# A change to a kernel

A Trainium2 kernel in Tile. Each change is traced through the code before it is run; then its result is given, and at the end why.

## The inputs

From the reference program:

~~~python
D_MODEL = 1024
BATCH = 1
SEQ = 2048
DEPTH = 1
DEC_BATCH = 8
DEC_SEQ = 16
PAST_LEN = 512
CHUNK = 64
SGU_CHUNK = 128
SB_BLOCK = 128
MIX_WIDTH = D_MODEL
SGU_WIDTH = MIX_WIDTH // 2
SGU_HEADS = 4
SGU_HEAD_DIM = SGU_WIDTH // SGU_HEADS
SB_WIDTH = MIX_WIDTH - SGU_WIDTH
SB_HEADS = 8
SB_HEAD_DIM = SB_WIDTH // SB_HEADS
D_FF = ((8 * D_MODEL // 3 + 127) // 128) * 128
CONV_WIDTH = 3
IN_WIDTH = 2 * SGU_WIDTH + 3 * SB_WIDTH
EPS = 1e-6
kernel_name = "hybrid_sgu_stickbreak_convffn_step"
_drawn_inputs = setup_inputs
def setup_inputs(seed: int = 0) -> dict:
    key = jax.random.key(seed)
    ks = jax.random.split(key, 24)
    n = lambda i, shape, s=1.0: jax.random.normal(ks[i], shape, jnp.float32) * s
    gain = lambda i, width: 1.0 + n(i, (DEPTH, width), 0.1)
    return {
        "x_prompt": n(0, (BATCH, SEQ, D_MODEL)),
        "x_sample": n(1, (DEC_BATCH, DEC_SEQ, D_MODEL)),
        "cache_sb_k": n(2, (DEPTH, DEC_BATCH, PAST_LEN, SB_HEADS, SB_HEAD_DIM)),
        "cache_sb_v": n(3, (DEPTH, DEC_BATCH, PAST_LEN, SB_HEADS, SB_HEAD_DIM)),
        "cache_ffn_conv": n(4, (DEPTH, DEC_BATCH, CONV_WIDTH - 1, 2 * D_FF)),
        "w_in": n(5, (DEPTH, D_MODEL, IN_WIDTH), D_MODEL ** -0.5),
        "g_pre_mix": gain(6, D_MODEL),
        "ln_v_g": gain(7, SGU_WIDTH),
        "ln_v_b": n(8, (DEPTH, SGU_WIDTH), 0.01),
        "w_spatial": n(9, (DEPTH, SGU_HEADS, SGU_CHUNK, SGU_CHUNK), SGU_CHUNK ** -0.5),
        "b_spatial": 1.0 + n(10, (DEPTH, SGU_HEADS, SGU_CHUNK), 0.1),
        "g_out_a": gain(11, SGU_WIDTH),
        "g_out_b": gain(12, SB_WIDTH),
        "w_out": n(13, (DEPTH, MIX_WIDTH, D_MODEL), MIX_WIDTH ** -0.5),
        "g_post_mix": gain(14, D_MODEL),
        "g_pre_ffn": gain(15, D_MODEL),
        "w_up": n(16, (DEPTH, D_MODEL, 2 * D_FF), D_MODEL ** -0.5),
        "conv_w": n(17, (DEPTH, CONV_WIDTH, 2 * D_FF), CONV_WIDTH ** -0.5),
        "conv_b": n(18, (DEPTH, 2 * D_FF), 0.01),
        "w_down": n(19, (DEPTH, D_FF, D_MODEL), D_FF ** -0.5),
        "g_post_ffn": gain(20, D_MODEL),
    }
def setup_inputs(seed=0):
    import zlib
    import numpy as np
    out = dict(_drawn_inputs(seed))
    spreads = {}
    factors = {'ln_v_b': 5.926, 'conv_b': 6.788}
    for name, (base, spread) in spreads.items():
        noise = np.random.default_rng([zlib.crc32(name.encode()), seed]).standard_normal(out[name].shape)
        drawn = base * np.exp(spread * noise) if base else spread * noise
        out[name] = __import__('jax').numpy.asarray(drawn.astype(out[name].dtype))
    for name, factor in factors.items():
        out[name] = (out[name] * factor).astype(out[name].dtype)
    return out
~~~

## The kernel

This version passes the check below. Parts that the changes do not touch are left out, as marked.

~~~python
from contextlib import ExitStack
import concourse.bass as bass
import concourse.tile as tile
from concourse import mybir
from concourse._compat import with_exitstack
F32 = mybir.dt.float32
F32R = mybir.dt.float32r
AF = mybir.ActivationFunctionType
ALU = mybir.AluOpType
PSUM = bass.MemoryType.PSUM
DRAM = bass.MemoryType.DRAM
P = 128
D = 1024
KD = D // P
SEQ = 2048
NSAMP = 128
NB, NS = 8, 16
TOK = SEQ + NSAMP
NTT = TOK // P
SGW = 512
HEADS, HD = 8, 64
PAST = 512
DFF = 2816
NF = DFF // P
# ... lines 25 to 31 stand in the diff
C_GPM, C_GOM, C_GPF, C_GOF = 0, 8, 16, 24
C_GA, C_GB = 32, 36
C_CW = 40
C_CB = C_CW + 3 * 2 * NF
C_N = C_CB + 2 * NF
@with_exitstack
def hybrid_kernel(ctx: ExitStack, tc: tile.TileContext, a: dict):
    nc = tc.nc
    dma = nc.sync.dma_start
    loaded = []
    def load(out, in_):
        with ExitStack() as c:
            if loaded:
                c.enter_context(tc.issue_after(loaded[-1]))
            loaded.append(dma(out, in_).ins)
    cpool = ctx.enter_context(tc.tile_pool(name="const", bufs=1, reuse_waits="tile"))
    dpool = ctx.enter_context(tc.tile_pool(name="dram", bufs=1, space=DRAM))
    ident = cpool.tile([P, P], F32, name="ident")
    ones = cpool.tile([P, P], F32, name="ones")
    mhalf = cpool.tile([P, 8], F32, name="mhalf")
    cvec = cpool.tile([P, C_N], F32, name="cvec")
# ... lines 53 to 56 left out
    nc.vector.tensor_copy(onesr, ones)
    masks = cpool.tile([P, NS], F32, name="masks")
    warm = cpool.tile([P, 1], F32, name="warm")
# ... lines 60 to 65 stand in the diff
            for i, (c0, c1) in enumerate(zip(cuts, cuts[1:])):
                sh = list(shape)
                sh[axis] = c1 - c0
                self.t.append(dpool.tile(sh, dt, name=f"{name}{i}").bitcast(F32))
        def parts(self, c0, c1):
            out = []
            for t, b0, b1 in zip(self.t, self.cuts, self.cuts[1:]):
                lo, hi = max(b0, c0), min(b1, c1)
                if lo < hi:
                    ix = [slice(None)] * self.axis + [slice(lo - b0, hi - b0)]
                    out.append((t[tuple(ix)], lo - c0, hi - c0))
            return out
    LATE = [0, PIECES[-1][0], TOK]
# ... lines 79 to 85 stand in the diff
    chains = []
    def tick():
        for g in list(chains):
            if next(g, StopIteration) is StopIteration:
                chains.remove(g)
    def finish():
        while chains:
            tick()
    def store(out, in_, then=None, wait=1):
        def chain():
            for _ in range(wait):
                yield
            stores.append(dma(out, in_).ins)
            if then is not None:
                stored.add(then)
        chains.append(chain())
    stored, stores = set(), []
    def drive(jobs, ready=(), more=()):
        more, nxt = list(more), []
# ... lines 105 to 116 left out
    def split(pool, src, shape, tag, bufs=None):
        hi = pool.tile(shape, F32R, tag=tag + "hi", name=tag + "hi", bufs=bufs)
        lo = pool.tile(shape, F32R, tag=tag + "lo", name=tag + "lo", bufs=bufs)
# ... lines 120 to 122 left out
    def weights(src, keep=None, out=None):
        wpool = wpools[-1]
        n = src.shape[1]
        wr = wpool.tile([P, KD, P], F32, tag="wr", name="wr", bufs=2)[:, :n]
# ... lines 127 to 129 left out
        hi, lo = out
# ... lines 131 to 143 left out
    def rstd_chain(pool, pspool, key, acc, n, width, shared=None, w=None):
# ... lines 145 to 148 left out
        out = pspool.tile([P, 512], F32, tag="st" + key, name="rb", bufs=1)
# ... lines 150 to 163 left out
        parts = 2 if w else 1
# ... lines 165 to 182 left out
        acc = pool.tile([P, 182], F32, tag="sqa" + key, name="sqa", bufs=1)
        for k0 in range(0, nk, 4):
# ... lines 185 to 187 left out
        return (yield from rstd_chain(pool, pspool, key, acc, n, width, w=182))[1]
    def sq_step(pool, key, acc, src, first, n, eng=None):
        if first:
            nc.scalar.activation(acc[:, :n], src, AF.Square)
        else:
            sq = pool.tile([P, TAIL if key == "y" else 384], F32, tag="sq1" + key, name="sq1", bufs=2)
            nc.scalar.activation(sq[:, :n], src, AF.Square)
            (eng or nc.gpsimd).tensor_tensor(out=acc[:, :n], in0=acc[:, :n], in1=sq[:, :n], op=ALU.add)
    held = set()
    def lock(key):
        while key in held:
            yield
        held.add(key)
    def mm3(ps, whi, wlo, ahi, alo, start, stop):
        nc.tensor.matmul(ps, lhsT=whi, rhs=ahi, start=start, stop=False)
        nc.tensor.matmul(ps, lhsT=whi, rhs=alo, start=False, stop=False)
        nc.tensor.matmul(ps, lhsT=wlo, rhs=ahi, start=False, stop=stop)
    kqs = ExitStack()
    kq, first = [], {}
    def open_kq():
        kq.append(kqs.enter_context(tc.tile_pool(name="p2k", bufs=1, reuse_waits="tile", side="right")))
    def load_keys(t, h, part):
        src, o0, o1 = k_s[h // 2].parts(NSAMP, TOK)[part]
        for hl in range(2):
            load(t.bitcast(F32)[hl * 64:hl * 64 + 64, o0:o1], src[hl, (h % 2) * 64:(h % 2 + 1) * 64])
# ... lines 213 to 221 stand in the diff
                    src[:, (h % 2) * 64:(h % 2 + 1) * 64].rearrange("j p n -> p j n"))
        return t
    with ExitStack() as c1:
        one = c1.enter_context(tc.tile_pool(name="p1c", bufs=1, reuse_waits="tile"))
        two = c1.enter_context(tc.tile_pool(name="p1b", bufs=2, reuse_waits="tile"))
        gat = c1.enter_context(tc.tile_pool(name="p1g", bufs=2, reuse_waits="tile"))
        prep = ExitStack()
        pre = prep.enter_context(tc.tile_pool(name="p1x", bufs=3, reuse_waits="tile", side="right"))
        wpools.append(c1.enter_context(tc.tile_pool(name="w1", bufs=2, reuse_waits="tile")))
        late = c1.enter_context(tc.tile_pool(name="p1l", bufs=2, reuse_waits="tile"))
        ps1 = c1.enter_context(tc.tile_pool(name="p1ps", bufs=6, space=PSUM, reuse_waits="tile"))
        ps1s = c1.enter_context(tc.tile_pool(name="p1st", bufs=1, space=PSUM, reuse_waits="tile"))
        def prep_chain(pc, H):
# ... lines 235 to 239 left out
            for k0 in range(0, KD, 4):
# ... lines 241 to 250 left out
                        yield
                sq_sum(pre, "p", acc, x[:, :, :n], k0 == 0, n)
                yield
# ... lines 254 to 282 stand in the diff
                        yield
                    fn()
                if len(H) < 4:
                    chains.append(chain())
                else:
                    fn()
            def feature(fw, evac):
                def run(w):
                    whi, wlo = w
                    ps = ps1.tile([P, 512], F32, tag="ps", name="psf")[:, :n]
                    for k in range(KD):
                        mm3(ps, whi[:, k], wlo[:, k], H[0][:, k, :n], H[1][:, k, :n], k == 0, k == KD - 1)
                        if k == 3:
                            tick()
                    evac(ps)
                return (lambda: weights(a["win_f"][fw])), run
            def token(which, evac):
                pss = []
                def fetch(k):
                    wk = gat.tile([P, 512], F32, tag="wk", name="wk", bufs=3)
                    load(wk, a["win_t"][which, k])
                    return split(gat, wk, [P, 512], "wk", bufs=3)
                def run(k, w):
                    whi, wlo = w
                    if k == 0:
                        pss.extend(ps1.tile([P, 512], F32, tag="ps", name="pst") for _ in range(ntile))
                    for i in range(ntile):
                        hi, lo = H[0][:, k, i * P:(i + 1) * P], H[1][:, k, i * P:(i + 1) * P]
                        nc.tensor.matmul(pss[i], lhsT=hi, rhs=whi, start=(k == 0), stop=False)
                        nc.tensor.matmul(pss[i], lhsT=hi, rhs=wlo, start=False, stop=False)
                        nc.tensor.matmul(pss[i], lhsT=lo, rhs=whi, start=False, stop=(k == KD - 1))
                    if k == KD - 1:
# ... lines 315 to 330 stand in the diff
                    bst = two.tile([P, 6], F32, tag="bst", name="bst")
                    nc.vector.bn_stats(out=bst, in_=vt)
# ... lines 333 to 336 left out
                    rs = two.tile([P, 1], F32, tag="rs", name="rs")
                    nc.gpsimd.tensor_tensor(out=rs, in0=ve, in1=mhalf[:, 0:1], op=ALU.pow)
                    yield
                    nc.vector.tensor_scalar(out=vt, in0=vt, scalar1=bag[:, 0:1], scalar2=rs[:, 0:1],
                                            op0=ALU.subtract, op1=ALU.mult)
# ... lines 342 to 349 stand in the diff
                vt = gat.tile([P, 512], F32, tag="vt", name="vt")
# ... lines 351 to 388 stand in the diff
                thl = late.tile([P, 2, 384], F32R, tag="thl", name="thl", bufs=3)[:, :, :n]
                if isq:
# ... lines 391 to 397 left out
                store((q_s if isq else k_s)[f].parts(c0, c0 + n)[0][0].rearrange("h p n -> p h n"),
                      thl.bitcast(F32), (ft, pi))
                if c0 == 0:
# ... lines 401 to 412 stand in the diff
        for pi in range(len(PIECES)):
            Hn = [] if pi + 1 < len(PIECES) else None
            jobs += piece_jobs(pi, H, Hn)
            if Hn is not None:
                H = Hn
        def early():
            while len(H) < 4:
                yield
            prep.close()
            open_kq()
            for g in (1, 0):
                first["K", g] = key_tile(g)
# ... lines 425 to 432 stand in the diff
            yield
            yield
# ... lines 435 to 442 stand in the diff
            tick()
        dma(ident, a["ident"])
        chains.append(load_consts())
# ... lines 446 to 556 stand in the diff
                if ("K", g) not in shared:
# ... lines 558 to 626 stand in the diff
        s0, n0, n1 = FBLK[fb]
        subs = [(o, min(182, n0 + n1 - o)) for o in range(0, n0 + n1, 182)]
# ... lines 629 to 641 left out
        nxt = fetch_x1(*subs[0])
# ... lines 643 to 659 left out
    ypool = ctx.enter_context(tc.tile_pool(name="y", bufs=1, reuse_waits="tile", side="right"))
    h2 = []
    with ExitStack() as c3:
        ains = [c3.enter_context(tc.tile_pool(name=f"p3a{i}", bufs=1, reuse_waits="tile")) for i in range(2)]
        two = c3.enter_context(tc.tile_pool(name="p3b", bufs=2, reuse_waits="tile"))
        ps3 = c3.enter_context(tc.tile_pool(name="p3ps", bufs=5, space=PSUM, reuse_waits="tile"))
        ps3s = c3.enter_context(tc.tile_pool(name="p3st", bufs=1, space=PSUM, reuse_waits="tile"))
        def mix_prep_chain(pi, A):
# ... lines 668 to 672 left out
            ob = []
            for f0, f1, pool in ((0, 3, ains[0]), (3, 4, two)):
                t = pool.tile([P, f1 - f0, 384], F32, tag="obr", name="ob", bufs=1)
                ob += [t[:, f, :n] for f in range(f1 - f0)]
# ... lines 677 to 683 stand in the diff
                sq_step(two, "x", acc, ob[f], f == 0, n, nc.vector)
            yield
# ... lines 686 to 697 left out
            def fetch(k):
                t = two.tile([P, 2, 384], F32, tag="x", name="x", bufs=3)
                (load if k < 6 else dma)(t[:, :, :n], a["xT"][:, k:k + 2, c0:c0 + n])
                x.append(t)
# ... lines 702 to 749 left out
                    st["sum"] = two.tile([P, 384], F32, tag="sumx", name="sumx")
# ... lines 751 to 753 left out
                ps = ps3.tile([P, 512], F32, tag="ps", name="psm")
# ... lines 755 to 777 left out
        jobs = []
# ... lines 779 to 784 left out
    with ExitStack() as c4:
        two = c4.enter_context(tc.tile_pool(name="p4b", bufs=2, reuse_waits="tile"))
        one = c4.enter_context(tc.tile_pool(name="p4c", bufs=1, reuse_waits="tile"))
        psu = c4.enter_context(tc.tile_pool(name="p4u", bufs=2, space=PSUM, reuse_waits="tile"))
        psd = c4.enter_context(tc.tile_pool(name="p4d", bufs=2, space=PSUM, reuse_waits="tile"))
# ... lines 790 to 794 left out
        NT = 726
        def block_jobs(fb, h2, h2n):
# ... lines 797 to 804 left out
                ps = psu.tile([P, 1024], F32, tag="pu", name="pu")
# ... lines 806 to 845 left out
            def down(f0, G, m, parts, w):
                dhi, dlo = w
                if f0 == 0 and m == 0:
                    st["acc"] = one.tile([P, KD, NT], F32, tag="acc", name="acc")
                acc = st["acc"]
                last = f0 + G == NF
                CS = [slice(0, 362), slice(362, NT)]
                if last and h2n is None:
                    CS = [slice(0, TAIL), slice(TAIL, NT)]
# ... lines 855 to 871 left out
                            st["sum", pi] = one.tile([P, TAIL], F32, tag=f"sumy{pi}", name="sumy")
# ... lines 873 to 878 left out
                def fetch():
                    if pi == 0:
                        if m == 0:
                            st["keep"] = hpool.tile([P, KD, 728], F32R, tag="hlo", name="wl").rearrange(
                                "p k n -> p (k n)")
                        n = G * P
                        out = None
                        if (m + 1) * 2 * n <= KD * 728:
                            out = [st["keep"][:, (2 * m + i) * n:(2 * m + i + 1) * n].rearrange(
                                "p (i n) -> p i n", i=G) for i in range(2)]
                        st["w", m] = weights(a["wdown"][m][:, f0:f0 + G], out=out)
                    return st["w", m]
# ... lines 891 to 907 left out
            def y_chain(acc, c, pi, ssum):
# ... lines 909 to 915 left out
                for k in range(KD):
                    o = acc[:, k, c]
                    xr = two.tile([P, 364], F32, tag="xr", name="xr", bufs=4)
# ... lines 919 to 924 left out
                    for (lo, gc, ln) in parts:
                        (nc.gpsimd if k % 2 else nc.vector).tensor_tensor(
                            out=xr[:, lo:lo + ln], in0=xr[:, lo:lo + ln], in1=o[:, lo:lo + ln], op=ALU.add)
                        store(a["o_yT"][k, :, gc:gc + ln], xr[:, lo:lo + ln], wait=0)
# ... lines 929 to 963 left out
        jobs = []
# ... lines 965 to 972 left out
def _layout(inputs):
# ... lines 974 to 978 left out
    def tiles(w):
        k, m = w.shape
        return w.reshape(k // P, P, m // P, P).transpose(2, 1, 0, 3)
    o = {}
# ... lines 983 to 989 stand in the diff
    o["wdown"] = tiles(i["w_down"][0])
    o["cvec"] = np.concatenate(
        [cols(i[n][0]) for n in ("g_pre_mix", "g_post_mix", "g_pre_ffn", "g_post_ffn", "g_out_a", "g_out_b")]
# ... lines 993 to 999 stand in the diff
    o["hist"] = i["cache_ffn_conv"][0].transpose(2, 0, 1).reshape(2 * NF, P, NB, 2).transpose(1, 0, 2, 3)
    o["ident"] = np.eye(P, dtype=f32)
# ... lines 1002 to 1020 left out
    kk = r["o_kT"].T
    v = r["o_v"]
    c = np.ascontiguousarray
    cs = r["o_cs"].transpose(2, 3, 1, 0).reshape(1, NB, 2, 2 * DFF)
# ... lines 1025 to 1029 left out
~~~

## The check

Each version is built for the chip and then run in the instruction-level simulator with its race detector on. The run must end, and the outputs must be finite and agree with the reference within bounds. A version can fail by a data race, a semaphore race, a deadlock, NaN or inf, wrong values, a read of memory that it has not written, or a refusal by the build. The simulator fills memory that was never written with NaN and refuses most reads of bytes that still belong to an earlier tile. Tile gives a tile its slot at its first write; tiles of one tag take their slots in the order in which the code first writes them, while other ready work may be reordered; a deadlock over slots is found when the kernel is built.

## Change 1, to the kernel above

~~~diff
--- before.py
+++ after.py
@@ -25,7 +25,7 @@
 EPS = 1e-6
 PIECES = [(0, 384), (384, 384), (768, 384), (1152, 384), (1536, 384), (1920, 256)]
 FBLK = [(0, 362, 364), (722, 364, 364), (1448, 364, 364)]
-ORDER = [0, 8, 9, 1, 10, 2, 11, 3, 12, 4, 13, 5, 14, 6, 15, 7]
+PAIRS = [0, 4, 1, 5, 2, 6, 3, 7]
 FGROUPS = [5, 5, 4, 4, 4]
 NPART = 2
 TAIL = 470
@@ -60,6 +60,7 @@
     nc.scalar.activation(warm, mhalf[:, 0:1], AF.Gelu_apprx_tanh)
     qs = cpool.tile([P, 2, 4, NSAMP], F32R, name="qs")
     ks = cpool.tile([P, 2, 4, NSAMP], F32R, name="ks")
+    rall = cpool.tile([P, NTT], F32, name="rall")
     class Scratch:
         def __init__(self, name, shape, axis, cuts, dt=F32):
             self.axis, self.cuts, self.t = axis, cuts, []
@@ -79,7 +80,8 @@
     q_s = [Scratch(f"q_s{f}_", [2, P, TOK], 2, LATE, F32R) for f in range(4)]
     k_s = [Scratch(f"k_s{f}_", [2, P, TOK], 2, LATE, F32R) for f in range(4)]
     v_s = Scratch("v_s", [TOK, 512], 0, LATE)
-    na_s = dpool.tile([2, 4, P, TOK], F32R, name="na_s")
+    va_s = Scratch("va_s", [TOK, 512], 0, LATE)
+    na_s = Scratch("na_s", [2, 4, P, TOK], 3, [p[0] for p in PIECES] + [TOK], F32R)
     ob_s = Scratch("ob_s", [4, P, TOK], 2, [0, NSAMP] + [NSAMP + c * 512 for c in range(1, 5)])
     x1_s = Scratch("x1_s", [KD, P, TOK], 2, [0, 768, 1536, TOK])
     wpools = []
@@ -213,9 +215,9 @@
     def key_tile(h):
         slot = 2 if h == HEADS - 1 else h % 3
         return kq[slot // 2].tile([P, SEQ], F32R, tag=f"K{slot}", name="K2", bufs=1)
-    def load_queries(h, c):
-        t = kq[0].tile([P, 2, 512], F32R, tag="Q", name="Q", bufs=4)
-        for src, o0, o1 in q_s[h // 2].parts(NSAMP + c * 512, NSAMP + (c + 1) * 512):
+    def load_queries(h, pr):
+        t = kq[0].tile([P, 2, 256], F32R, tag="Q", name="Q", bufs=5)
+        for src, o0, o1 in q_s[h // 2].parts(NSAMP + pr * 256, NSAMP + (pr + 1) * 256):
             for hl in range(2):
                 rows = slice(hl * 64, hl * 64 + 64)
                 load(t.bitcast(F32)[rows, :, o0:o1],
@@ -254,29 +256,18 @@
             r, rp = yield from rstd_chain(late, ps1s, "p", acc, n, D, w=384)
             rb = late.tile([P, 384], F32, tag="rb", name="rb")
             nc.vector.tensor_copy(rb[:, :n], rp[:, :n])
+            nc.vector.tensor_copy(rall[:, c0 // P:(c0 + n) // P], r[:, :n // P])
             H += [r, rb]
         lng = one.tile([P, 2, 512], F32, name="lng")
-        bsp = one.tile([P, 2, 4, P], F32, name="bsp")
-        wst = one.tile([P, 2, 4, P], F32, name="wst")
         def load_consts():
             yield
             dma(lng, a["ln"])
-            dma(bsp, a["bsp"])
-            nc.gpsimd.memset(wst, 0.0)
-            dma(wst[:, 1], a["wst"])
-            for b in range(NB):
-                dma(wst[b * NS:(b + 1) * NS, 0, :, b * NS:(b + 1) * NS], a["wst"][0:NS, :, 0:NS])
-            for i in range(2):
-                nc.gpsimd.affine_select(out=wst[:, i], in_=wst[:, i], pattern=[[0, 4], [1, P]],
-                                        compare_op=ALU.is_ge, fill=0.0, base=0, channel_multiplier=-1)
             yield
             dma(masks, a["masks"])
         def piece_jobs(pi, H, Hn):
             c0, n = PIECES[pi]
             ntile = n // P
             jobs = []
-            us_ = []
-            va = []
             def when_ready(fn):
                 def chain():
                     while len(H) < 4:
@@ -315,16 +306,10 @@
                         for i in range(ntile):
                             evac(i, pss[i])
                 return [(lambda k=k: fetch(k), lambda w, k=k: run(k, w)) for k in range(KD)]
-            def evac_u(f, ps):
-                if f == 0:
-                    us_.append(gat.tile([P, 4, 384], F32, tag="u", name="u"))
-                u = us_[0]
-                nc.vector.tensor_tensor(out=u[:, f, :n], in0=ps, in1=H[3][:, :n], op=ALU.mult)
-                nc.scalar.activation(u[:, f, :n], u[:, f, :n], AF.Gelu_apprx_tanh)
             def evac_va(i, ps):
                 vt = gat.tile([P, 512], F32, tag="va", name="va", bufs=4)
                 nc.scalar.activation(vt, ps, AF.Gelu_apprx_tanh, scale=H[2][:, i:i + 1])
-                va.append(vt)
+                r0 = c0 + i * P
                 def chain():
                     for _ in range(i):
                         yield
@@ -342,8 +327,9 @@
                     nc.vector.tensor_tensor(out=vt, in0=vt, in1=lng[:, 0], op=ALU.mult)
                     yield
                     nc.vector.tensor_tensor(out=vt, in0=vt, in1=lng[:, 1], op=ALU.add)
-                    if c0 + i * P == 0:
+                    if r0 == 0:
                         dma(a["o_sgv"], vt)
+                    store(va_s.parts(r0, r0 + P)[0][0], vt)
                 chains.append(chain())
             def evac_v(i, ps):
                 r0 = c0 + i * P
@@ -351,38 +337,6 @@
                 nc.scalar.activation(vt, ps, AF.Copy, scale=H[2][:, i:i + 1])
                 store(a["o_v"][r0:r0 + P], vt)
                 store(v_s.parts(r0, r0 + P)[0][0], vt)
-                if i == ntile - 1:
-                    chains.append(gate_chain())
-            def gate_chain():
-                u = us_[0]
-                for i in range(ntile):
-                    ps = ps1.tile([P, 4, P], F32, tag="ps", name="psg")
-                    kind = 0 if c0 + i * P == 0 else 1
-                    for h in range(4):
-                        nc.tensor.matmul(ps[:, h], lhsT=va[i][:, h * P:(h + 1) * P], rhs=wst[:, kind, h],
-                                         start=True, stop=True)
-                    mx = two.tile([P, 4, P], F32, tag="mx", name="mx", bufs=1)
-                    nc.vector.tensor_tensor(out=mx, in0=ps, in1=bsp[:, kind], op=ALU.add)
-                    us = u[:, :, i * P:(i + 1) * P]
-                    nc.vector.tensor_tensor(out=us, in0=us, in1=mx, op=ALU.mult)
-                yield
-                acc = two.tile([P, 384], F32, tag="sumg", name="sumg", bufs=1)
-                for f in range(4):
-                    sq_step(two, "g", acc, u[:, f, :n], f == 0, n, nc.vector)
-                yield
-                yield
-                ra = (yield from rstd_chain(two, ps1s, "g", acc, n, SGW, w=384))[1]
-                for f in range(4):
-                    nhl = late.tile([P, 2, 384], F32R, tag="thl", name="nhl", bufs=3)[:, :, :n]
-                    nc.vector.scalar_tensor_tensor(out=u[:, f, :n], in0=u[:, f, :n],
-                                                   scalar=cvec[:, C_GA + f:C_GA + f + 1], in1=ra[:, :n],
-                                                   op0=ALU.mult, op1=ALU.mult)
-                    nc.scalar.copy(nhl[:, 0], u[:, f, :n])
-                    nc.vector.tensor_tensor(out=nhl[:, 1], in0=u[:, f, :n], in1=nhl[:, 0].bitcast(F32),
-                                            op=ALU.subtract)
-                    store(na_s.bitcast(F32)[:, f, :, c0:c0 + n].rearrange("h p n -> p h n"), nhl.bitcast(F32))
-                    if f == 1:
-                        yield
             def evac_qk(ft, ps):
                 isq, f = ft < 4, ft % 4
                 tf = late.tile([P, 384], F32, tag="tf", name="tf")
@@ -401,12 +355,10 @@
                     nc.vector.tensor_copy((qs if isq else ks)[:, :, f], thl[:, :, :NSAMP].bitcast(F32))
                 if ft == 4 and Hn is not None:
                     chains.append(prep_chain(PIECES[pi + 1], Hn))
-            for f in range(4):
-                jobs.append(feature(f, lambda ps, f=f: when_ready(lambda: evac_u(f, ps))))
-            jobs += token(1, evac_va)
-            jobs += token(0, evac_v)
+            jobs += token(1, lambda i, ps: when_ready(lambda: evac_va(i, ps)))
+            jobs += token(0, lambda i, ps: when_ready(lambda: evac_v(i, ps)))
             for ft in (4, 5, 6, 7, 0, 1, 2, 3):
-                jobs.append(feature(4 + ft, lambda ps, ft=ft: evac_qk(ft, ps)))
+                jobs.append(feature(ft, lambda ps, ft=ft: evac_qk(ft, ps)))
             return jobs
         jobs = []
         H = H0 = []
@@ -425,8 +377,8 @@
             for g in range(2):
                 load_keys(first["K", g], g, 0)
                 yield
-                for c in (2, 0):
-                    first["Q", g, c] = load_queries(g, c)
+                for pr in (PAIRS[1], PAIRS[0]):
+                    first["Q", g, pr] = load_queries(g, pr)
                     yield
             while (4, len(PIECES) - 1) not in stored:
                 yield
@@ -435,8 +387,8 @@
             for g in range(2):
                 load_keys(first["K", g], g, 1)
                 yield
-        head = jobs[-24]
-        jobs[-24] = (head[0], lambda w: (chains.append(early()), head[1](w)))
+        head = jobs[-20]
+        jobs[-20] = (head[0], lambda w: (chains.append(early()), head[1](w)))
         ready = [jobs[0][0]()]
         chains.append(prep_chain(PIECES[0], H0))
         for _ in range(4):
@@ -446,111 +398,127 @@
         drive(jobs, ready)
         finish()
     with ExitStack() as c2:
-        sam = c2.enter_context(tc.tile_pool(name="p2s", bufs=1, reuse_waits="tile"))
+        fil = c2.enter_context(tc.tile_pool(name="p2f", bufs=1, reuse_waits="tile"))
         c2.push(kqs)
         two = c2.enter_context(tc.tile_pool(name="p2b", bufs=2, reuse_waits="tile"))
         kq.append(two)
-        psz = c2.enter_context(tc.tile_pool(name="p2z", bufs=4, space=PSUM, reuse_waits="tile"))
-        pst = c2.enter_context(tc.tile_pool(name="p2t", bufs=3, space=PSUM, reuse_waits="tile"))
+        psz = c2.enter_context(tc.tile_pool(name="p2z", bufs=3, space=PSUM, reuse_waits="tile"))
+        pst = c2.enter_context(tc.tile_pool(name="p2t", bufs=2, space=PSUM, reuse_waits="tile"))
         pso = c2.enter_context(tc.tile_pool(name="p2o", bufs=1, space=PSUM, reuse_waits="tile"))
-        def weigh(W, step, fill, hide):
-            big = W > 1024
-            s = two.tile([P, 2048 if big else 1024], F32, tag="sB" if big else "sS", name="s", bufs=3)
-            S = two.tile([P, 2056 if big else 1032], F32, tag="SB" if big else "SS", name="S")
+        psf = c2.enter_context(tc.tile_pool(name="p2g", bufs=2, space=PSUM, reuse_waits="tile"))
+        def weigh(W, step, fill, hide, carry):
+            s = two.tile([P, 1024], F32, tag="s", name="s", bufs=4)
+            S = two.tile([P, 1032], F32, tag="S", name="S", bufs=3)
             for c0 in range(0, W, step):
                 cn = min(step, W - c0)
                 z = psz.tile([P, 512], F32, tag="z", name="z")[:, :cn]
                 fill(z, c0, cn)
                 nc.scalar.activation(s[:, c0:c0 + cn], z, AF.Sigmoid)
-                if c0 + cn == W:
+                if hide and c0 + cn == W:
                     hide(s)
                 nc.gpsimd.tensor_scalar(out=S[:, c0:c0 + cn], in0=s[:, c0:c0 + cn], scalar1=-1.0, scalar2=1.0,
                                         op0=ALU.mult, op1=ALU.add)
-            nc.gpsimd.memset(S[:, W:W + 1], 1.0)
+            if carry is None:
+                nc.gpsimd.memset(S[:, W:W + 1], 1.0)
+            else:
+                nc.vector.tensor_copy(S[:, W:W + 1], carry)
             R = S[:, 0:W][:, ::-1]
-            nc.vector.tensor_tensor_scan(out=R, data0=R, data1=R, initial=1.0, op0=ALU.mult, op1=ALU.bypass)
+            nc.vector.tensor_tensor_scan(out=R, data0=R, data1=R, initial=1.0 if carry is None else carry,
+                                         op0=ALU.mult, op1=ALU.bypass)
             nc.vector.tensor_tensor(out=s[:, :W], in0=s[:, :W], in1=S[:, 1:W + 1], op=ALU.mult)
-            return s
-        def transposed(w, W, wT):
-            nb = (W + P - 1) // P
-            for j0 in range(0, nb, 4):
-                jn = min(4, nb - j0)
-                pt = pst.tile([P, 4, P], F32, tag="pt", name="pt")
-                full = 0
-                for j in range(jn):
-                    kn = min(P, W - (j0 + j) * P)
-                    nc.tensor.transpose(pt[:kn, j], w[:, (j0 + j) * P:(j0 + j) * P + kn], ident)
-                    if kn == P:
-                        full += 1
-                    else:
-                        nc.scalar.copy(wT[:kn, j0 + j], pt[:kn, j])
-                if full:
-                    nc.scalar.copy(wT[:, j0:j0 + full], pt[:, :full])
+            return s, S[:, 0:1]
         loaded.append(stores[-1])
         units = []
-        obs = sam.tile([P, 4, NSAMP], F32, name="obs")
-        sam.tile([P, 176], F32, name="pad")
+        obs = fil.tile([P, 4, NSAMP], F32, name="obs")
         def sample_unit(b):
             W = PAST + NS
+            H = W // 2
             st = {}
             def pre():
-                qb = sam.tile([P, 2, 640], F32R, tag="qb", name="qb")
-                nc.gpsimd.memset(qb.bitcast(F32), 0.0)
+                qb = [fil.tile([P, KD * P], F32R, tag=t, name="qb", bufs=2)[:, :640] for t in ("xh", "xl")]
                 for hl in range(2):
+                    nc.gpsimd.memset(qb[hl].bitcast(F32), 0.0)
                     for g in range(2):
                         rows = slice(g * 64, g * 64 + 64)
                         nc.vector.tensor_copy(
-                            qb[rows, hl].rearrange("p (k c) -> p k c", c=160)[:, :, g * NS:(g + 1) * NS],
+                            qb[hl][rows].rearrange("p (k c) -> p k c", c=160)[:, :, g * NS:(g + 1) * NS],
                             qs[rows, hl, :, b * NS:(b + 1) * NS].bitcast(F32))
-                vnew = sam.tile([NS, 512], F32, tag="vnew", name="vnew")
+                vnew = fil.tile([P, 512], F32, tag="va", name="vnew", bufs=2)[:NS]
                 load(vnew, v_s.parts(b * NS, (b + 1) * NS)[0][0])
-                khi = sam.tile([P, 4, W], F32R, tag="ckhi", name="ckhi")
-                klo = sam.tile([P, 4, W], F32R, tag="cklo", name="cklo")
-                kr = sam.tile([P, 4, 512], F32, tag="vc", name="kr")[:, :, :PAST]
-                load(kr, a["ckT"][b])
-                tc.keep_in_program_order(nc.scalar.copy(khi[:, :, :PAST], kr))
-                tc.keep_in_program_order(nc.vector.tensor_tensor(
-                    out=klo[:, :, :PAST], in0=kr, in1=khi[:, :, :PAST].bitcast(F32), op=ALU.subtract))
-                for hl, kk in enumerate((khi, klo)):
-                    nc.vector.tensor_copy(kk[:, :, PAST:], ks[:, hl, :, b * NS:(b + 1) * NS].bitcast(F32))
-                vc = sam.tile([P, 4, 512], F32, tag="vc", name="vc")
+                vc = fil.tile([P, 4, 512], F32, tag="ub", name="vc", bufs=2)
+                k = []
+                for c in range(2):
+                    k0, k1 = c * H, min((c + 1) * H, PAST)
+                    n = k1 - k0
+                    kr = fil.tile([P, 4 * H], F32, tag="xr", name="kr").rearrange("p (k n) -> p k n", k=4)[:, :, :n]
+                    load(kr, a["ckT"][b][:, :, k0:k1])
+                    hi, lo = (fil.tile([P, 4 * H], F32R, tag=f"fw{2 * c + i}", name=f"ck{i}").rearrange(
+                        "p (k n) -> p k n", k=4) for i in range(2))
+                    tc.keep_in_program_order(nc.scalar.copy(hi[:, :, :n], kr))
+                    tc.keep_in_program_order(nc.vector.tensor_tensor(
+                        out=lo[:, :, :n], in0=kr, in1=hi[:, :, :n].bitcast(F32), op=ALU.subtract))
+                    if n < H:
+                        for hl, kk in enumerate((hi, lo)):
+                            nc.vector.tensor_copy(kk[:, :, n:], ks[:, hl, :, b * NS:(b + 1) * NS].bitcast(F32))
+                    k.append((hi, lo))
                 load(vc, a["cv"][b])
-                st["k"], st["v"] = (qb, khi, klo), (vc, vnew)
+                st["k"], st["v"] = (qb, k), (vc, vnew)
             def weights_():
-                qb, khi, klo = st["k"]
+                qb, k = st["k"]
                 def fill(z, c0, cn):
+                    hi, lo = k[c0 // H]
                     for kt in range(4):
-                        q0, q1 = qb[:, 0, kt * P:(kt + 1) * P], qb[:, 1, kt * P:(kt + 1) * P]
-                        mm3(z, q0, q1, khi[:, kt, c0:c0 + cn], klo[:, kt, c0:c0 + cn], kt == 0, kt == 3)
+                        q0, q1 = (q[:, kt * P:(kt + 1) * P] for q in qb)
+                        mm3(z, q0, q1, hi[:, kt], lo[:, kt], kt == 0, kt == 3)
                 def hide(s):
                     nc.gpsimd.tensor_tensor(out=s[:, PAST:W], in0=s[:, PAST:W], in1=masks, op=ALU.mult)
-                st["w"] = weigh(W, W // 2, fill, hide)
+                st["w"] = weigh(W, H, fill, hide, None)[0]
             def transposes():
-                st["wT"] = sam.tile([P, 5, P], F32, tag="wTs", name="wT")
-                transposed(st["w"], W, st["wT"])
+                w = st["w"]
+                wT = st["wT"] = fil.tile([P, 8 * P], F32, tag="nhl", name="wTs").rearrange("p (j c) -> p j c", c=P)
+                pt = pst.tile([P, 4, P], F32, tag="pt", name="pt")
+                for j in range(4):
+                    nc.tensor.transpose(pt[:, j], w[:, j * P:(j + 1) * P], ident)
+                nc.scalar.copy(wT[:, :4], pt)
+                pt = pst.tile([P, 4, P], F32, tag="pt", name="pt")
+                nc.tensor.transpose(pt[:NS, 0], w[:, PAST:W], ident)
+                nc.scalar.copy(wT[:NS, 4], pt[:NS, 0])
             def values(part):
                 if part:
                     return
                 vc, vnew = st["v"]
-                po = pso.tile([P, 4, 64], F32, tag="po", name="po")
-                for kt in range(4):
-                    cs = slice(kt * P, (kt + 1) * P)
-                    for j in range(5):
-                        kn = P if j < 4 else NS
-                        nc.tensor.matmul(po[:, kt], lhsT=vc[:, j, cs] if j < 4 else vnew[:, cs],
-                                         rhs=st["wT"][:kn, j, (kt // 2) * 64:(kt // 2) * 64 + 64],
-                                         start=(j == 0), stop=(j == 4))
-                for kt in range(4):
-                    for g in range(2):
-                        o = (kt % 2) * 32 + g * NS
-                        nc.vector.tensor_copy(obs[g * 64:g * 64 + 64, kt, b * NS:(b + 1) * NS],
-                                              po[g * 64:g * 64 + 64, kt, o:o + NS])
+                wT = st["wT"]
+                po = pso.tile([P, 256], F32, tag="po", name="pos")[:, :P]
+                for j in range(5):
+                    kn = P if j < 4 else NS
+                    for kt in range(4):
+                        cs = slice(kt * P, (kt + 1) * P)
+                        nc.tensor.matmul(po[kt * 32:(kt + 1) * 32], lhsT=wT[:kn, j, kt * 32:(kt + 1) * 32],
+                                         rhs=vc[:, j, cs] if j < 4 else vnew[:, cs], start=(j == 0), stop=(j == 4))
+                o = fil.tile([P, 512], F32, tag="o", name="os", bufs=2)[:, :P]
+                nc.scalar.copy(o, po)
+                pt = pst.tile([P, 4, P], F32, tag="pt", name="pt")
+                nc.tensor.transpose(pt[:, 0], o, ident)
+                for g in range(2):
+                    rows = slice(g * 64, g * 64 + 64)
+                    nc.vector.tensor_copy(obs[rows, :, b * NS:(b + 1) * NS], pt[rows, 0].rearrange(
+                        "p (k c) -> p k c", c=32)[:, :, g * NS:(g + 1) * NS])
                 if b == NB - 1:
                     dma(ob_s.parts(0, NSAMP)[0][0].rearrange("f p n -> p f n"), obs)
             return pre, weights_, transposes, values
-        def prompt_unit(hp, t, g, shared):
-            W = P * (t + 1)
-            h, c = 2 * hp + g, t // 4
+        def sections(pr):
+            n = 2 * pr + 2
+            if n <= 8:
+                return [(0, n)]
+            left = 4 if n <= 12 else 8
+            return [(left, n), (0, left)]
+        def prompt_unit(hp, pr, sec, i, g, shared):
+            t = 2 * pr + i
+            b0, b1 = sections(pr)[sec]
+            n = min(b1, t + 1) - b0
+            own = b0 + n == t + 1
+            W = P * n
+            h, c = 2 * hp + g, pr // 2
             cs = slice(NSAMP + c * 512, NSAMP + (c + 1) * 512)
             st = {}
             def pre():
@@ -558,69 +526,185 @@
                     shared["K", g] = key_tile(h)
                     for part in range(2):
                         load_keys(shared["K", g], h, part)
-                if ("Q", g, c) not in shared:
-                    shared["Q", g, c] = load_queries(h, c)
+                if ("Q", g, pr) not in shared:
+                    shared["Q", g, pr] = load_queries(h, pr)
             def weights_():
-                if g == 0 and t == ORDER[2]:
+                if "V" not in shared and pr == PAIRS[1]:
                     shared["V"] = two.tile([P, 16, P], F32, tag="V", name="V", bufs=1)
                     for src, o0, o1 in v_s.parts(NSAMP, TOK):
                         load(shared["V"][:, o0 // P:o1 // P],
                              src[:, hp * P:(hp + 1) * P].rearrange("(j p) c -> p j c", p=P))
-                K2, Q = shared["K", g], shared["Q", g, c]
-                tq = (t % 4) * P
+                K2, Q = shared["K", g], shared["Q", g, pr]
                 def fill(z, c0, cn):
                     for j in range(2):
-                        nc.tensor.matmul(z, lhsT=Q[:, j, tq:tq + P], rhs=K2[:, c0:c0 + cn],
+                        nc.tensor.matmul(z, lhsT=Q[:, j, i * P:(i + 1) * P], rhs=K2[:, b0 * P + c0:b0 * P + c0 + cn],
                                          start=(j == 0), stop=(j == 1))
                 def hide(s):
                     nc.gpsimd.affine_select(out=s[:, W - P:W], in_=s[:, W - P:W], pattern=[[-1, P]],
                                             compare_op=ALU.is_gt, fill=0.0, base=0, channel_multiplier=1)
-                st["w"] = weigh(W, 512, fill, hide)
+                st["w"], shared["left", t, g] = weigh(W, 512, fill, hide if own else None,
+                                                      None if own else shared["left", t, g])
             def transposes():
-                if t % 2 == 0:
-                    big = t >= 8
-                    shared["T", t, g] = two.tile([P, 16 if big else 8, 2 * P], F32, tag="wTB" if big else "wTS",
-                                                 name="wT")
-                transposed(st["w"], W, shared["T", t - t % 2, g][:, :, (t % 2) * P:(t % 2 + 1) * P])
+                for j0 in range(b0, b0 + n, 4):
+                    jn = min(4, b0 + n - j0)
+                    if ("T", pr, j0, g) not in shared:
+                        shared["T", pr, j0, g] = two.tile([P, 4, 2 * P], F32, tag="wT", name="wT", bufs=6)
+                    pt = pst.tile([P, 4, P], F32, tag="pt", name="pt")
+                    for j in range(jn):
+                        nc.tensor.transpose(pt[:, j], st["w"][:, (j0 - b0 + j) * P:(j0 - b0 + j + 1) * P], ident)
+                    nc.scalar.copy(shared["T", pr, j0, g][:, :jn, i * P:(i + 1) * P], pt[:, :jn])
             def values(part):
-                if g == 0 or t % 2 == 0:
+                if g == 0 or i == 0:
                     return
-                cut = [(t + 1) * i // NPART for i in range(NPART + 1)]
-                if part == 0:
-                    st["po"] = pso.tile([P, 2 * P], F32, tag="po", name="po")
-                po = st["po"]
+                cut = [b0 + n * p // NPART for p in range(NPART + 1)]
+                if part == 0 and own:
+                    shared["po", pr] = pso.tile([P, 2 * P], F32, tag="po", name="po")
+                po = shared["po", pr]
                 for j in range(cut[part], cut[part + 1]):
                     q = slice(P if j == t else 0, 2 * P)
+                    last = j == (b1 - 1 if b0 == 0 else -1)
+                    first_ = own and j == b0
                     for gg in range(2):
+                        T = shared["T", pr, b0 + (j - b0) // 4 * 4, gg]
                         nc.tensor.matmul(po[gg * 64:gg * 64 + 64, q], lhsT=shared["V"][:, j, gg * 64:(gg + 1) * 64],
-                                         rhs=shared["T", t - 1, gg][:, j, q], start=(j == 0), stop=(j == t))
-                if part < NPART - 1:
+                                         rhs=T[:, (j - b0) % 4, q], start=first_, stop=last)
+                if part < NPART - 1 or b0:
                     return
                 if ("ob", c) not in shared:
                     shared["ob", c] = two.tile([P, 512], F32, tag="ob", name="ob")
                     shared["n", c] = 0
                 ob = shared["ob", c]
-                nc.vector.tensor_copy(ob[:, (t % 4 - 1) * P:(t % 4 + 1) * P], po)
+                nc.vector.tensor_copy(ob[:, (pr % 2) * 256:(pr % 2 + 1) * 256], po)
                 shared["n", c] += 1
                 if shared["n", c] == 2:
                     dma(ob_s.parts(cs.start, cs.stop)[0][0][hp], ob)
-            return pre, weights_, transposes, values
-        SAMPLES = [(hp, i) for hp in range(3) for i in (7, 11, 15)][:NB]
+            return pre, weights_, transposes, values, W
+        wst = fil.tile([P, 2, 4, P], F32, name="wst")
+        bst = fil.tile([P, 2, 4], F32, name="bst")
+        ga = fil.tile([P, 512], F32, name="ga")
+        def load_gating():
+            dma(bst, a["bst"])
+            dma(ga, a["ga"])
+            nc.gpsimd.memset(wst, 0.0)
+            dma(wst[:, 1], a["wst"])
+            for b in range(NB):
+                dma(wst[b * NS:(b + 1) * NS, 0, :, b * NS:(b + 1) * NS], a["wst"][0:NS, :, 0:NS])
+            for i in range(2):
+                nc.gpsimd.affine_select(out=wst[:, i], in_=wst[:, i], pattern=[[0, 4], [1, P]],
+                                        compare_op=ALU.is_ge, fill=0.0, base=0, channel_multiplier=-1)
+        def gate_chain(i, u):
+            kind = 0 if i == 0 else 1
+            vt = fil.tile([P, 512], F32, tag="va", name="va", bufs=2)
+            load(vt, va_s.parts(i * P, (i + 1) * P)[0][0])
+            yield
+            pm = psf.tile([P, 4, P], F32, tag="pf", name="pm")
+            for h in range(4):
+                nc.tensor.matmul(pm[:, h], lhsT=wst[:, kind, h], rhs=vt[:, h * P:(h + 1) * P], start=True, stop=True)
+            o = fil.tile([P, 512], F32, tag="o", name="o", bufs=2)
+            for h in range(4):
+                hs = slice(h * P, (h + 1) * P)
+                nc.vector.scalar_tensor_tensor(out=o[:, hs], in0=pm[:, h], scalar=bst[:, kind, h:h + 1],
+                                               in1=u[:, hs], op0=ALU.add, op1=ALU.mult)
+            six = two.tile([P, 6], F32, tag="six", name="six")
+            nc.vector.bn_stats(out=six, in_=o)
+            mv = two.tile([P, 2], F32, tag="mv", name="mv")
+            nc.vector.bn_aggr(out=mv, in_=six)
+            ms = two.tile([P, 1], F32, tag="ms", name="ms")
+            nc.vector.scalar_tensor_tensor(out=ms, in0=mv[:, 0:1], scalar=mv[:, 0:1], in1=mv[:, 1:2],
+                                           op0=ALU.mult, op1=ALU.add)
+            nc.vector.tensor_scalar(out=ms, in0=ms, scalar1=EPS, scalar2=None, op0=ALU.add)
+            rs = two.tile([P, 1], F32, tag="rs", name="rs")
+            nc.gpsimd.tensor_tensor(out=rs, in0=ms, in1=mhalf[:, 0:1], op=ALU.pow)
+            yield
+            nc.vector.scalar_tensor_tensor(out=o, in0=o, scalar=rs, in1=ga, op0=ALU.mult, op1=ALU.mult)
+            yield
+            pt = psf.tile([P, 4, P], F32, tag="pf", name="pn")
+            for h in range(4):
+                nc.tensor.transpose(pt[:, h], o[:, h * P:(h + 1) * P], ident)
+            nhl = fil.tile([P, 2, 4, P], F32R, tag="nhl", name="nhl")
+            nc.scalar.copy(nhl[:, 0], pt)
+            nc.vector.tensor_tensor(out=nhl[:, 1], in0=pt, in1=nhl[:, 0].bitcast(F32), op=ALU.subtract)
+            dst = na_s.parts(i * P, (i + 1) * P)[0][0]
+            for hl in range(2):
+                store(dst[hl].rearrange("f p n -> p f n"), nhl[:, hl].bitcast(F32))
+        def gating():
+            load_gating()
+            uw = []
+            for k in range(KD):
+                wr = fil.tile([P, 1056], F32, tag="xr", name="ur")[:, :512]
+                load(wr, a["win_u"][k])
+                w = fil.tile([P, 2, 528], F32R, tag=f"fw{k}", name="uw")[:, :, :512]
+                g = cvec[:, C_GPM + k:C_GPM + k + 1]
+                nc.scalar.activation(w[:, 0], wr, AF.Copy, scale=g)
+                nc.vector.scalar_tensor_tensor(out=w[:, 1], in0=wr, scalar=g, in1=w[:, 0].bitcast(F32),
+                                               op0=ALU.mult, op1=ALU.subtract)
+                uw.append(w)
+                yield
+            def fetch(i):
+                xr = fil.tile([P, 1056], F32, tag="xr", name="xr")[:, :KD * P].rearrange("p (k n) -> p k n", n=P)
+                load(xr, a["xT"][:, :, i * P:(i + 1) * P])
+                hi, lo = (fil.tile([P, KD * P], F32R, tag=t, name=t, bufs=2).rearrange("p (k n) -> p k n", n=P)
+                          for t in ("xh", "xl"))
+                nc.scalar.copy(hi, xr)
+                nc.vector.tensor_tensor(out=lo, in0=xr, in1=hi.bitcast(F32), op=ALU.subtract)
+                return hi, lo
+            x = fetch(0)
+            n = 0
+            for i in range(NTT):
+                if n == 0:
+                    n = m = 4 if i < 8 else 3
+                    ub = fil.tile([P, 4, 512], F32, tag="ub", name="ub", bufs=2)
+                nxt = fetch(i + 1) if i + 1 < NTT else None
+                ps = psf.tile([P, 512], F32, tag="pf", name="pu")
+                for k in range(KD):
+                    hi, lo, w = x[0][:, k], x[1][:, k], uw[k]
+                    nc.tensor.matmul(ps, lhsT=hi, rhs=w[:, 0], start=(k == 0), stop=False)
+                    nc.tensor.matmul(ps, lhsT=hi, rhs=w[:, 1], start=False, stop=False)
+                    nc.tensor.matmul(ps, lhsT=lo, rhs=w[:, 0], start=False, stop=(k == KD - 1))
+                    if k % 2:
+                        yield
+                nc.scalar.activation(ub[:, m - n], ps, AF.Copy, scale=rall[:, i:i + 1])
+                n -= 1
+                if n == 0:
+                    nc.scalar.activation(ub[:, :m], ub[:, :m], AF.Gelu_apprx_tanh)
+                    def rest(i=i, m=m, ub=ub):
+                        for j in range(m):
+                            yield from gate_chain(i - m + 1 + j, ub[:, j])
+                    chains.append(rest())
+                x = nxt
+        NSTEP = KD + NTT * 4
+        SAMPLES = [4 + 5 * b for b in range(NB)]
+        work = []
         for hp in range(4):
             shared = first if hp == 0 else {}
-            for i, t in enumerate(ORDER):
-                if (hp, i) in SAMPLES:
-                    units.append(sample_unit(SAMPLES.index((hp, i))))
-                for g in range(2):
-                    units.append(prompt_unit(hp, t, g, shared))
-        PRE, LAG = 4, 3
+            for pr in PAIRS:
+                for sec in range(len(sections(pr))):
+                    for i in range(2):
+                        for g in range(2):
+                            units.append(prompt_unit(hp, pr, sec, i, g, shared))
+        for b in reversed(range(NB)):
+            units.insert(SAMPLES[b] - b, sample_unit(b) + (0,))
+        PRE, LAG = 6, 3
         stages = [(0, -PRE, ()), (1, 0, ())]
         stages += [(3, LAG + 1 + part, (part,)) for part in reversed(range(NPART))]
         stages += [(2, LAG, ())]
+        begin = max(SAMPLES) + LAG + 1 + NPART + 1
+        total = sum(u[4] for u in units[begin:-6])
+        fill_, done, steps = gating(), 0, 0
         for i in range(-PRE, len(units) + LAG + 1 + NPART):
             for stage, lag, args in stages:
                 if 0 <= i - lag < len(units):
                     units[i - lag][stage](*args)
+            if begin <= i < len(units):
+                done += units[i][4]
+                while steps * total < NSTEP * done and fill_:
+                    if next(fill_, StopIteration) is StopIteration:
+                        fill_ = None
+                    steps += 1
+                    tick()
+        while fill_ and next(fill_, StopIteration) is not StopIteration:
+            tick()
+        finish()
     wpools.append(ctx.enter_context(tc.tile_pool(name="w3", bufs=2, reuse_waits="tile", side="right")))
     hpool = ctx.enter_context(tc.tile_pool(name="h2", bufs=1, reuse_waits="tile", side="right"))
     def ffn_prep_chain(pool, pspool, fb, out, free):
@@ -677,7 +761,7 @@
                 for src, o0, o1 in ob_s.parts(c0, c0 + n):
                     dma(t[:, :, o0:o1], src[f0:f1].rearrange("f p n -> p f n"))
             for hl, t in enumerate((ahi, alo)):
-                dma(t.bitcast(F32)[:, 0:4, :n], na_s.bitcast(F32)[hl, :, :, c0:c0 + n].rearrange("f p n -> p f n"))
+                dma(t.bitcast(F32)[:, 0:4, :n], na_s.parts(c0, c0 + n)[0][0][hl].rearrange("f p n -> p f n"))
             yield
             acc = two.tile([P, 384], F32, tag="suma", name="suma", bufs=1)
             for f in range(4):
@@ -983,7 +1067,8 @@
     x = np.concatenate([i["x_sample"].reshape(NSAMP, D), i["x_prompt"].reshape(SEQ, D)], 0)
     o["xT"] = x.T.reshape(KD, P, TOK).transpose(1, 0, 2)
     w = i["w_in"][0]
-    o["win_f"] = tiles(np.concatenate([w[:, 0:512], w[:, 1024:2048]], 1))
+    o["win_f"] = tiles(w[:, 1024:2048])
+    o["win_u"] = w[:, 0:512].reshape(KD, P, 512)
     o["win_t"] = np.stack([w[:, 2048:2560], w[:, 512:1024]]).reshape(2, KD, P, 512)
     o["wout"] = tiles(i["w_out"][0])
     o["wup"] = tiles(i["w_up"][0])
@@ -993,7 +1078,8 @@
         + [cols(i["conv_w"][0].reshape(-1)), cols(i["conv_b"][0])], 1)
     o["ln"] = np.broadcast_to(np.stack([i["ln_v_g"][0], i["ln_v_b"][0]]), (P, 2, 512))
     bs = i["b_spatial"][0]
-    o["bsp"] = np.broadcast_to(np.stack([np.tile(bs[:, :NS], (1, NB)), bs]), (P, 2, 4, P))
+    o["bst"] = np.stack([np.tile(bs[:, :NS], (1, NB)), bs]).transpose(2, 0, 1)
+    o["ga"] = np.broadcast_to(i["g_out_a"][0], (P, 512))
     o["wst"] = i["w_spatial"][0].transpose(2, 0, 1)
     o["ckT"] = i["cache_sb_k"][0].transpose(0, 2, 3, 1).reshape(NB, 4, P, PAST).transpose(0, 2, 1, 3)
     o["cv"] = i["cache_sb_v"][0].reshape(NB, 4, P, 512).transpose(0, 2, 1, 3)
~~~

### Trace

1. Hunks, in order.
 - `ORDER` becomes `PAIRS`, eight pairs of query blocks.
 - `rall` [P,17] joins the constants; `va_s` is new; `na_s` is cut by `PIECES`.
 - `load_queries` takes a pair: "Q" is [P,2,256], five slots.
 - Phase 1 loses `bsp`, `wst`, `evac_u` and `gate_chain`; `evac_va` stores to `va_s`; the job index goes from -24 to -20.
 - Phase 2 PSUM: `psz` 3, `pst` 2, `pso` 1, `psf` 2.
 - `weigh` gets `carry`; tags "s" (4 slots) and "S" (3 slots).
 - Sample units use `fil` tags xh, xl, va, ub, xr, fw0 to fw3, nhl, o.
 - Prompt units are split by `sections`, with "wT" in six slots and "po" in one.
 - Gating runs in phase 2, interleaved after `begin`.
 - `_layout` gains `win_u`, `bst`, `ga`; `win_f` shrinks.

2. Phase 1 names. `rall[:, c0 // P:(c0 + n) // P]` takes `r[:, :n // P]`. The pieces give columns 0-3, 3-6, and so on up to 15-17, so all 17 are written before phase 2, and `H[2][:, i:i + 1]` already treats `r` as a per-token scalar. A piece now has 16 token jobs and 8 feature jobs, 24 in all, so `jobs[-20]` is the last piece's job 4. It was job 4 of 28 before, when the first four were features. The start of `early` moves a little later in the token stream, and nothing is lost. `feature(ft, ...)` matches `win_f` without its first 512 columns. Closed.

3. Space in phase 2, bytes per partition.
 - `fil`: obs 2048, xh and xl 16384, va 4096, ub 16384, xr 4224, eight fw 33792, nhl 4096, o 4096, wst 4096, bst 32, ga 2048. Sum 91296.
 - `two`: s 16384, S 12384, wT 24576, V 8192, ob 4096, K2 8192, small tiles about 256. Sum 74080.
 - `p2k`: K0 and K1 16384, Q 10240. Sum 26624.
 - Constants: about 11 KB from the printed tiles.

 The total is near 203000 against the roughly 208 KiB (212992) that the Trainium skill's SBUF page gives as usable. PSUM is 3+2+1+2 = 8 banks. Space does not refuse it, as far as printed.

4. Operands. The sample output `po[kt * 32:(kt + 1) * 32]` starts at partitions 0, 32, 64 and 96, which are the legal column tiles. GpSimd touches only SBUF in `weigh` and `gate_chain`; PSUM is read by ScalarE and VectorE. In `gate_chain` each `scalar_tensor_tensor` has one PSUM input. No illegal operand shows.

5. The unit list. `sections(0)` to `sections(3)` give one section. `sections(4)` has n = 10 and gives [(4,10),(0,4)]; `sections(7)` gives [(8,16),(0,8)]. The loop is `for sec`, then `for i`, then `for g`, so a split pair runs four units of section 0 and then four of section 1. With samples inserted at final indices 4, 9, ..., 39, head pair 0 begins: 0-3 pair 0; 4 sample 0; 5-8 pair 4 section 0; 9 sample 1; 10-13 pair 4 section 1; 14 sample 2.

6. "Q" slots. `early` fills four: (0,4), (0,0), (1,4), (1,0). Pair 1 is prepared at iterations 9 and 10. The fifth slot serves g = 0. The sixth request can take a slot of pair 0, last read at unit 3; even if it had to wait for pair 4's g = 0 tile, that tile's last matmul, unit 12, needs no load queued later. Closed.

7. "S" slots. Question: how long does one S tile live? `return s, S[:, 0:1]` hands out a view of the tile itself, and `shared["left", t, g]` holds it. Section 1 reads it in `nc.vector.tensor_copy(S[:, W:W + 1], carry)` and as `initial` of the scan. A tile's release depends on all its accessors, so S of section 0 lives until the matching section 1 unit.

 By hand for pair 4, `S = two.tile(..., tag="S", ..., bufs=3)`:
 - unit 5 (t=8, g=0): S_a, first written by the GpSimd `tensor_scalar`, slot 1;
 - unit 6 (t=8, g=1): S_b, slot 2;
 - unit 7 (t=9, g=0): S_c, slot 3;
 - unit 8 (t=9, g=1): S_d needs a fourth slot;
 - unit 9 (sample 1): S_e;
 - unit 10 (t=8, g=0, section 1): S_f, then the read of S_a.

 The earlier S tiles, of pair 0 and sample 0, have no later reader and drain, so the three slots are free at first.

8. Can anything free a slot for S_d? S_a is released after unit 10 copies it into S_f and scans. The copy's destination is S_f, and the scan works on S_f after the loop's `tensor_scalar` has written it. S_f is of the same tag and is first written after S_d and S_e in code order. So S_d waits for S_a, S_b or S_c; each waits for a reader that writes S_f or a later tile; and those come behind S_d. Reordering of other ready work does not help, since the order within a tag is fixed. The cycle is closed on every schedule. Even out of order, S_f could not get a slot, as all three are held.

9. "po" has one slot. Pair 4's `shared["po", pr]` is first written by unit 8's values, part 0, at iteration 8+4 = 12, and is finished by unit 13's values. Sample 1's values run at iteration 13 and ask for `pso.tile(..., tag="po", ... name="pos")`. `pos` must wait for pair 4's release. Later in the same call the sample takes a "pt" tile to transpose `o`, which is copied from `pos`. Stage 3 is emitted before stage 2, so that "pt" comes before unit 10's "pt". Units 10-13 must transpose to give the `T` that pair 4's last accumulation reads. So po waits on T, T on the later "pt" tiles, and these on the sample's "pt", which waits on `pos`. This is a second cycle, independent of the first.

10. "wT" and "s", briefly. Six [P,4,256] slots: pair 4's section 0 takes j0 = 4 and 8 for two g, four tiles; section 1 takes two more. "s" is read by `transposes` at lag 3, so four slots suffice. Neither closes a cycle.

11. Gating, briefly. `begin` = 39+3+1+2+1 = 46, after sample 7's last values stage at 39+5 = 44, so xh, xl and fw0 to fw3 pass over cleanly. `load` chains the queue order, and a K0 load waiting for head 0 can hold a `va` load back, but the matmuls that free K0 need no gating data. `na_s.parts` with piece cuts gives one part per 128 tokens and one per piece. Closed.

12. Weighing. Operands, space and written names show no earlier refusal. The S cycle comes first: three slots, four carried tiles, and readers that need yet another tile of the same tag. It is certain on every schedule, and the po/pt cycle follows for the same pair. The forecast is that scheduling at build finds no slot to give to unit 8's S and reports a deadlock.

Verdict before the run: it deadlocks (chance of passing: 4 in 100).

### Result

The version deadlocked.

~~~text
DeadlockException: Deadlock detected!
Tile S_4293 (needed by I-4305, InstMemset from kernel.py::422) is waiting for a slot of tag 'S' (without tag= or offset=, a tile's tag is its name) of pool 'p2b' (bufs=3); all of that tag's slots are held by S_4198, S_4218, S_4238.
Tile qb_4654 (needed by I-4656, InstMemset from kernel.py::440) is waiting for a slot of tag 'xh' of pool 'p2f' (bufs=2); all of that tag's slots are held by qb_4266, qb_4470.
Tile qb_4655 (needed by I-4659, InstMemset from kernel.py::440) is waiting for a slot of tag 'xl' of pool 'p2f' (bufs=2); all of that tag's slots are held by qb_4267, qb_4471.
Tile s_4443 (needed by I-4448, InstActivation from kernel.py::416) is waiting for a slot of tag 's' (without tag= or offset=, a tile's tag is its name) of pool 'p2b' (bufs=4); all of that tag's slots are held by s_4292, s_4353, s_4403, s_4423.
Tile vnew_4478 (needed by I-4479, InstDMACopy from kernel.py::46) is waiting for a slot of tag 'va' of pool 'p2f' (bufs=2); all of that tag's slots are held by vnew_4121, vnew_4274.
Tile ck0_4489 (needed by I-4493, InstTensorCopy from kernel.py::462) is waiting for a slot of tag 'fw2' of pool 'p2f' (bufs=1); all of that tag's slots are held by ck0_4285.
Tile z_4566 (needed by I-4567, InstMatmult from kernel.py::204) is waiting for a slot of tag 'z' (without tag= or offset=, a tile's tag is its name) of pool 'p2z' (bufs=3); all of that tag's slots are held by z_4445, z_4498, z_4551.
Tile ck1_4490 (needed by I-4494, InstTensorCopy from kernel.py::462) is waiting for a slot of tag 'fw3' of pool 'p2f' (bufs=1); all of that tag's slots are held by ck1_4286.
If the tiles on a line above must be live at the same time, raise bufs= for their tag or give some of them another tag.
  line 1103, in kernel: with tile.TileContext(nc, schedule_with_timeline_sim=True) as tc:
~~~

## Trying a fix

Steps 7 and 8: S_4293 is unit 8's tile, stopped at its memset; S_4198, S_4218, S_4238 are units 5 to 7, held by their carries. Step 9's po/pt cycle hides behind it. Carries need small copies; `pos` can use `psf`, idle until gating.

~~~diff
--- before.py
+++ after.py
@@ -489,5 +489,5 @@
                 vc, vnew = st["v"]
                 wT = st["wT"]
-                po = pso.tile([P, 256], F32, tag="po", name="pos")[:, :P]
+                po = psf.tile([P, 512], F32, tag="pf", name="pos")[:, :P]
                 for j in range(5):
                     kn = P if j < 4 else NS
@@ -543,6 +543,10 @@
                     nc.gpsimd.affine_select(out=s[:, W - P:W], in_=s[:, W - P:W], pattern=[[-1, P]],
                                             compare_op=ALU.is_gt, fill=0.0, base=0, channel_multiplier=1)
-                st["w"], shared["left", t, g] = weigh(W, 512, fill, hide if own else None,
-                                                      None if own else shared["left", t, g])
+                st["w"], left = weigh(W, 512, fill, hide if own else None,
+                                      None if own else shared["left", t, g])
+                if b0:
+                    kept = two.tile([P, 1], F32, tag="left", name="left", bufs=4)
+                    nc.vector.tensor_copy(kept, left)
+                    shared["left", t, g] = kept[:, 0:1]
             def transposes():
                 for j0 in range(b0, b0 + n, 4):
~~~

Each S now drains within its own unit. Four small slots cover the four carries of a split pair, all read before the next split pair writes. `pos` no longer waits for an open `po`; sample 7's values run at iteration 43, before gating begins at 46. PSUM stays at eight banks and SBUF grows by little. The main risk is a wait between prefetched loads, or a numerical fault, that the deadlock hid. Chance of passing: 73 in 100.

The patched version passed the check.

The patched version passed the check, and was not run on a chip. The patch cures the slot wait: an S tile no longer outlives its own unit. It gives up no part of the change; it adds one small copy per unit of a split pair's section 0 and puts `pos` in slots that gating uses later. The two hunks ran together, so the run does not prove that the `psf` hunk was needed.

## Why change 1 failed

The rule is Tile's: a slot is released only after the last access to its tile, and tiles of one tag are first written in code order. A carry that is a view keeps the whole tile, and its reader writes a later tile of the same tag. Before the change `weigh` handled a row in one unit and returned no view of S, and each `po` was closed before a sample asked for one.

On a chip. The build stops while the instructions are being ordered, so no program exists and nothing reaches a chip.

The trace in hindsight. Steps 7 and 8 decided it, and hold. Step 4 is wrong in one detail: in `gate_chain` only the `scalar_tensor_tensor` that reads `pm` has a PSUM input, and the ones that write `ms` and rescale `o` read SBUF alone; its conclusion is not affected. Step 7's first writer is right in code order, though the message shows the `memset` as the instruction in need. Recounted, the `fil` sum 91296, `two` 74080 and `begin` 46 hold.

Step 9's second cycle over "po" and "pt" follows from the code, but no message shows it, and the patched version removes it together with the first. That the patched version passed agrees with the conclusions of steps 3, 4, 6, 10 and 11. Step 3's constants partly rested on omitted lines.

To carry over. When a change keeps a view of a pooled tile for a later pass, count the tiles of its tag that are held until their readers run against `bufs`, and check whether the reader, or a tile first written before it, needs another slot of that tag.
